# Sliding-window attention: per-task attention outputs split over the two halves of one PSUM bank, value matmuls issued in pairs, and output-projection waits per token tile

A Trainium2 kernel in raw Bass, reviewed for correctness before it was run.

## The reference

~~~python
import math
import jax, jax.numpy as jnp
from jax import lax
import numpy as np
D_MODEL = 1024
BATCH = 1
SEQ = 256
DEPTH = 2
N_MIXERS = 2
N_POOL_LAYERS = (DEPTH + 1) // 2
N_ATTN_LAYERS = DEPTH // 2
POOL_WINDOWS = (2, 4, 8, 16)
N_POOL_GROUPS = len(POOL_WINDOWS)
POOL_GROUP_DIM = D_MODEL // N_POOL_GROUPS
HEAD_DIM = 64
N_Q_HEADS = D_MODEL // HEAD_DIM
N_KV_HEADS = 4
GQA_GROUP = N_Q_HEADS // N_KV_HEADS
WINDOW = 128
BLOCK = 128
ROPE_THETA = 500000.0
ROT_DIM = HEAD_DIM // 4
D_FF = 2816
LN_EPS = 1e-5
DEEPNORM_ALPHA = (2 * DEPTH) ** 0.25
DEEPNORM_BETA = (8 * DEPTH) ** -0.25
NEG_INF = -1e30
kernel_name = "hybrid_pool_swa_sink_macaron_deepnorm"
def layer_norm(x, g, b):
    xf = x.astype(jnp.float32)
    mu = jnp.mean(xf, axis=-1, keepdims=True)
    xc = xf - mu
    var = jnp.mean(xc * xc, axis=-1, keepdims=True)
    y = xc * lax.rsqrt(var + LN_EPS) * g.astype(jnp.float32) + b.astype(jnp.float32)
    return y.astype(x.dtype)
def post_norm(x, sub, g, b):
    return layer_norm(DEEPNORM_ALPHA * x + sub, g, b)
def swiglu(x, w_gate, w_up, w_down):
    h = jax.nn.silu(x @ w_gate) * (x @ w_up)
    return h @ w_down
def pool_mixer(x, w, b, scale):
    B, S, D = x.shape
    xf = x.astype(jnp.float32)
    cs = jnp.pad(jnp.cumsum(xf, axis=1), ((0, 0), (1, 0), (0, 0)))
    csg = cs.reshape(B, S + 1, N_POOL_GROUPS, POOL_GROUP_DIM)
    t = jnp.arange(S)
    means = []
    for g, win in enumerate(POOL_WINDOWS):
        lo = jnp.maximum(t + 1 - win, 0)
        cnt = jnp.minimum(t + 1, win).astype(jnp.float32)
        seg = csg[:, 1:, g] - csg[:, lo, g]
        means.append(seg / cnt[None, :, None])
    pooled = jnp.stack(means, axis=2)
    u = (pooled - xf.reshape(B, S, N_POOL_GROUPS, POOL_GROUP_DIM)).astype(x.dtype)
    y = jnp.einsum('bsgc,gcd->bsgd', u, w).reshape(B, S, D) + b
    return y * scale
def rotary_tables(positions):
    inv_freq = ROPE_THETA ** (-jnp.arange(0, ROT_DIM, 2, dtype=jnp.float32) / ROT_DIM)
    ang = positions.astype(jnp.float32)[..., None] * inv_freq
    return jnp.cos(ang)[:, :, None, :], jnp.sin(ang)[:, :, None, :]
def apply_partial_rotary(t, cos, sin):
    tf = t.astype(jnp.float32)
    half = ROT_DIM // 2
    t1 = tf[..., :half]
    t2 = tf[..., half:ROT_DIM]
    rot = jnp.concatenate([t1 * cos - t2 * sin, t2 * cos + t1 * sin], axis=-1)
    return jnp.concatenate([rot, tf[..., ROT_DIM:]], axis=-1).astype(t.dtype)
def swa_sink_attention(x, cos, sin, w_qkv, b_qkv, sinks, w_o, b_o):
    B, S, D = x.shape
    nb = S // BLOCK
    qkv = x @ w_qkv + b_qkv
    q, k, v = jnp.split(qkv, [N_Q_HEADS * HEAD_DIM, (N_Q_HEADS + N_KV_HEADS) * HEAD_DIM], axis=-1)
    q = apply_partial_rotary(q.reshape(B, S, N_Q_HEADS, HEAD_DIM), cos, sin)
    k = apply_partial_rotary(k.reshape(B, S, N_KV_HEADS, HEAD_DIM), cos, sin)
    v = v.reshape(B, S, N_KV_HEADS, HEAD_DIM)
    q = q.reshape(B, nb, BLOCK, N_KV_HEADS, GQA_GROUP, HEAD_DIM)
    def band(t):
        t = t.reshape(B, nb, BLOCK, N_KV_HEADS, HEAD_DIM)
        prev = jnp.pad(t[:, :-1], ((0, 0), (1, 0), (0, 0), (0, 0), (0, 0)))
        return jnp.concatenate([prev, t], axis=2)
    kb, vb = band(k), band(v)
    s = jnp.einsum('bnqkgd,bnskd->bkgnqs', q, kb).astype(jnp.float32) * (HEAD_DIM ** -0.5)
    qi = jnp.arange(BLOCK)[:, None] + BLOCK
    kj = jnp.arange(2 * BLOCK)[None, :]
    diff = qi - kj
    in_win = (diff >= 0) & (diff < WINDOW)
    key_pos = jnp.arange(nb)[:, None, None] * BLOCK - BLOCK + kj[None]
    valid = in_win[None] & (key_pos >= 0)
    s = jnp.where(valid, s, NEG_INF)
    sink = sinks.astype(jnp.float32).reshape(N_KV_HEADS, GQA_GROUP)[None, :, :, None, None, None]
    m = jnp.maximum(jnp.max(s, axis=-1, keepdims=True), sink)
    p = jnp.exp(s - m)
    denom = jnp.sum(p, axis=-1, keepdims=True) + jnp.exp(sink - m)
    p = (p / denom).astype(x.dtype)
    o = jnp.einsum('bkgnqs,bnskd->bnqkgd', p, vb).reshape(B, S, N_Q_HEADS * HEAD_DIM)
    return o @ w_o + b_o
def setup_inputs(seed: int = 0) -> dict:
    key = jax.random.key(seed)
    ks = jax.random.split(key, 16)
    f32 = jnp.float32
    D, F = D_MODEL, D_FF
    QKV = (N_Q_HEADS + 2 * N_KV_HEADS) * HEAD_DIM
    x = jax.random.normal(ks[0], (BATCH, SEQ, D), f32)
    offs = jax.random.randint(ks[1], (BATCH, 1), 0, 1024, dtype=jnp.int32)
    positions = jnp.arange(SEQ, dtype=jnp.int32)[None, :] + offs
    ln_g = 1.0 + 0.02 * jax.random.normal(ks[2], (DEPTH, 3, D), f32)
    ln_b = 0.02 * jax.random.normal(ks[3], (DEPTH, 3, D), f32)
    ffn_w_gate = jax.random.normal(ks[4], (DEPTH, 2, D, F), f32) * D ** -0.5
    ffn_w_up = jax.random.normal(ks[5], (DEPTH, 2, D, F), f32) * D ** -0.5
    ffn_w_down = jax.random.normal(ks[6], (DEPTH, 2, F, D), f32) * (F ** -0.5 * DEEPNORM_BETA)
    pool_w = jax.random.normal(ks[7], (N_POOL_LAYERS, N_POOL_GROUPS, POOL_GROUP_DIM, POOL_GROUP_DIM), f32) * (POOL_GROUP_DIM ** -0.5 * DEEPNORM_BETA)
    pool_b = 0.01 * jax.random.normal(ks[8], (N_POOL_LAYERS, D), f32)
    pool_scale = 1.0 + 0.1 * jax.random.normal(ks[9], (N_POOL_LAYERS, D), f32)
    attn_w_qkv = jax.random.normal(ks[10], (N_ATTN_LAYERS, D, QKV), f32) * D ** -0.5
    attn_b_qkv = 0.01 * jax.random.normal(ks[11], (N_ATTN_LAYERS, QKV), f32)
    attn_sinks = 0.5 * jax.random.normal(ks[12], (N_ATTN_LAYERS, N_Q_HEADS), f32)
    attn_w_o = jax.random.normal(ks[13], (N_ATTN_LAYERS, N_Q_HEADS * HEAD_DIM, D), f32) * ((N_Q_HEADS * HEAD_DIM) ** -0.5 * DEEPNORM_BETA)
    attn_b_o = 0.01 * jax.random.normal(ks[14], (N_ATTN_LAYERS, D), f32)
    return {"x": x, "positions": positions, "ln_g": ln_g, "ln_b": ln_b,
            "ffn_w_gate": ffn_w_gate, "ffn_w_up": ffn_w_up, "ffn_w_down": ffn_w_down,
            "pool_w": pool_w, "pool_b": pool_b, "pool_scale": pool_scale,
            "attn_w_qkv": attn_w_qkv, "attn_b_qkv": attn_b_qkv, "attn_sinks": attn_sinks,
            "attn_w_o": attn_w_o, "attn_b_o": attn_b_o}
def reference(x, positions, ln_g, ln_b, ffn_w_gate, ffn_w_up, ffn_w_down,
              pool_w, pool_b, pool_scale,
              attn_w_qkv, attn_b_qkv, attn_sinks, attn_w_o, attn_b_o):
    cos, sin = rotary_tables(positions)
    for i in range(DEPTH):
        x = post_norm(x, 0.5 * swiglu(x, ffn_w_gate[i, 0], ffn_w_up[i, 0], ffn_w_down[i, 0]), ln_g[i, 0], ln_b[i, 0])
        j = i // N_MIXERS
        if i % N_MIXERS == 0:
            mix = pool_mixer(x, pool_w[j], pool_b[j], pool_scale[j])
        else:
            mix = swa_sink_attention(x, cos, sin, attn_w_qkv[j], attn_b_qkv[j], attn_sinks[j], attn_w_o[j], attn_b_o[j])
        x = post_norm(x, mix, ln_g[i, 1], ln_b[i, 1])
        x = post_norm(x, 0.5 * swiglu(x, ffn_w_gate[i, 1], ffn_w_up[i, 1], ffn_w_down[i, 1]), ln_g[i, 2], ln_b[i, 2])
    return x
_drawn_inputs = setup_inputs
def setup_inputs(seed=0):
    import zlib
    import numpy as np
    out = dict(_drawn_inputs(seed))
    spreads = {}
    factors = {'pool_b': 8.0, 'attn_b_qkv': 8.0, 'attn_sinks': 8.0, 'attn_b_o': 8.0}
    for name, (base, spread) in spreads.items():
        noise = np.random.default_rng([zlib.crc32(name.encode()), seed]).standard_normal(out[name].shape)
        drawn = base * np.exp(spread * noise) if base else spread * noise
        out[name] = __import__('jax').numpy.asarray(drawn.astype(out[name].dtype))
    for name, factor in factors.items():
        out[name] = (out[name] * factor).astype(out[name].dtype)
    return out
~~~

## The kernel before

This version passed the check below.

Parts that the change does not touch are left out, as marked.

~~~python
import math
from contextlib import ExitStack
import numpy as np
import concourse.bass as bass
from concourse import mybir
P = 128
D = 1024
S = 256
F = 2816
KT = D // P
TT = S // P
UNITS = F // P
FFNS = 4
HD = 64
NQ = 16
NKV = 4
ROT = 16
HALF = ROT // 2
THETA = 500000.0
WINDOWS = (2, 4, 8, 16)
GC = D // len(WINDOWS)
ALPHA = 4.0 ** 0.25
EPS = 1e-5
SCALE = HD ** -0.5
NEG = -1e30
LAST = 3
QKV_UNITS = 6
POOL_UNITS = 2
WO_UNITS = 8
RAW_UNITS = 1
FIRST = 2
WIDE = UNITS - 3
G0 = [0, UNITS, 2 * UNITS, 3 * UNITS + QKV_UNITS]
D0 = [0, UNITS + POOL_UNITS, 2 * UNITS + POOL_UNITS, 3 * UNITS + POOL_UNITS + WO_UNITS]
G_QKV = 3 * UNITS
D_POOL = UNITS
D_WO = 3 * UNITS + POOL_UNITS
X0 = [g - RAW_UNITS for g in G0]
X_QKV = G_QKV - RAW_UNITS
EXTRA = 2
G_SLOTS = 3
D_SLOTS = 4
T_EVENT = {1: 1, 2: 2, 3: 3, 4: 4}
SQUARED = {1: 1, 2: 1, 3: 1, 4: 1, 5: 0}
FFN_NORM = [0, 2, 3, 5]
FFN_EVENT = [0, 1, 2, 4]
QKV_EVENT = 3
def trunk_kernel(nc, x, positions, ln_g, ln_b, w_gate, w_up, w_down, pool_w, pool_b, pool_scale,
# ... lines 49 to 52 left out
    ALU = mybir.AluOpType
    ACT = mybir.ActivationFunctionType
    AX = mybir.AxisListType
    with ExitStack() as ctx:
        def sb(name, shape, dt=f32):
            return ctx.enter_context(nc.sbuf_tensor(name, shape, dt))
        def sem(name):
            return ctx.enter_context(nc.semaphore(name))
# ... lines 61 to 66 left out
        xT = sb("xT", [P, KT, 2, S], f32r)
        xT_hi, xT_lo = xT[:, :, 0, :], xT[:, :, 1, :]
        hT_hi = sb("hT_hi", [P, D_SLOTS, S], f32r)
        hT_lo = sb("hT_lo", [P, D_SLOTS, S], f32r)
# ... lines 71 to 89 left out
        sm = sb("sm", [P, 2, 6, 4])
        vd = sb("vd", [P, TT, NKV, HD])
        qT = sb("qT", [P, KT, S])
        kT = sb("kT", [P, NKV, S])
# ... lines 94 to 105 left out
        ps = ctx.enter_context(nc.psum_tensor("ps", [P, 8, 512], f32))
        ACC = [[ps[:, 2 * t + h, :] for h in range(2)] for t in range(TT)]
        WORK = 4
# ... lines 109 to 170 left out
        pT_ps = sem("pT_ps")
        pT_a = sem("pT_a")
        pT_v = sem("pT_v")
        oT_ps = sem("oT_ps")
        oT_hi_done = sem("oT_hi_done")
        oT_lo_done = sem("oT_lo_done")
        y_done = sem("y_done")
        out_done = sem("out_done")
        WO_AT = ((), (), (2, 3), (), (4, 5), (6,), (7,), ())
        K_PARTS, K_HALVES = ((0, 2), (2, 4), (4, 8)), ((0, 4), (4, 8))
        K_UP = ((0, 4), (4, 6), (6, 8))
        TASKS = [(g, n) for g in range(NKV) for n in range(TT)]
# ... lines 183 to 190 left out
        def pool_raw(j):
            return raw_d[:, (D_POOL // 2) % 2, j, :]
        def after(eng, s, value):
            if not isinstance(value, int) or value > 0:
                eng.wait_ge(s, value)
        def raw_unit(G, half):
# ... lines 197 to 216 left out
        def tokens_bank(t):
            return ps[:, WORK + 2 + t, :].rearrange("p (u m f) -> p u m f", u=2, m=2)
        def g_half(buf, slot, half):
            return buf[:, slot, half * 1024:(half + 1) * 1024].rearrange("p (k f) -> p k f", k=KT)
# ... lines 221 to 224 left out
        def unit_bank(u, m):
            return ps[:, WORK + 2 * (u % 2) + m, :]
        def x_bank(e, t, q):
            return ps[:, WORK + 2 * t + q, :] if e == QKV_EVENT else ACC[t][q]
        two_banks = ps[:, WORK:WORK + 2, :].rearrange("p b (h j) -> p (b h) j", h=2)
        rtmp = kx[:, 1024:1280].rearrange("p (a h j) -> p a h j", a=2, h=8)
        prevT = kx[:, 1280:1408].rearrange("p (a q) -> p a q", a=1)
        block = ctx.enter_context(nc.Block())
        @block.sync
        def _(sp):
# ... lines 235 to 240 left out
            def load_gate_up(f, c, it=0):
                C = G0[f] // 2 + c
# ... lines 243 to 249 left out
            def load_down(f, c, it=0):
                E = D0[f] // 2 + c
                after(sp, d_lo_done, d_count(2 * (E - 1)) + 4 * it)
                if E == D_POOL // 2 + 2:
                    sp.wait_ge(acc_done, 8)
                for m in range(2):
                    sp.dma_start(raw_d[:, E % 2, m, :], down_v[f, :, bass.ds(2 * c + m + 4 * it, 1), :].rearrange("p a d -> p (a d)")).then_inc(d_in[E % 2], 16)
            def load_d(E, srcs):
                after(sp, d_lo_done, d_count(2 * (E - 1)))
                for m, src in enumerate(srcs):
                    dst = raw_d[:, E % 2, m, :]
# ... lines 261 to 278 left out
            for f in range(FFNS):
# ... lines 280 to 292 left out
                if f == 2:
                    for i, j in enumerate((2, 0, 1)):
                        C = G_QKV // 2 + i
# ... lines 296 to 299 left out
                        if i < 2:
                            load_d(D_WO // 2 + i, [wo_v[:, 2 * i + m] for m in range(2)])
                    for i in range(2, 4):
                        load_d(D_WO // 2 + i, [wo_v[:, 2 * i + m] for m in range(2)])
                        if i == 2:
                            load_gate_up(3, 0)
# ... lines 306 to 380 left out
                    if n == 0:
                        if t == 1:
                            gp.wait_ge(xn_done, 2)
                        low_half(1, 1, t)
                    elif t == 0 and n in (2, 3):
                        low_half(*next_first(n - 1, 1), 1)
                    gp.wait_ge(stat_done, 2 * n + t + 1)
                    gp.tensor_tensor(rstd[:, t, 1:2], rstd[:, t, 0:1], mhalf[:, :], ALU.pow).then_inc(rstd_done, 1)
        def attention_act(act, g_split, d_split):
            def wo_split(k):
                d_split(D_WO + k)
            def duplicate(t):
                act.wait_ge(qkv_sb, t + 1)
                act.activation(kd[:, t, :, 1, :], kd[:, t, :, 0, :], ACT.Copy).then_inc(dup_done, 1)
            def transposed(c, t):
                act.wait_ge(qkT_ps, 2 * c + t + 1)
                bank = ps[:, (2 if c == 2 else WORK + 2) + t, :].rearrange("p (a s) -> p a s", a=4)
                if c == 0:
                    act.activation(kT[:, :, t * P:(t + 1) * P], bank, ACT.Copy).then_inc(qkT_done, 1)
                else:
                    act.activation(qT[:, 4 * c - 4:4 * c, t * P:(t + 1) * P], bank, ACT.Copy, scale=SCALE).then_inc(qkT_done, 1)
            def diag(i):
                g, n = TASKS[i]
                if n == 1:
                    act.wait_ge(s_done, i + 1)
                    after(act, pT_ps, i - 1)
                    act.activation(sc[i % 2][:, :, 0:P], two_banks[:, :, P:2 * P], ACT.Copy).then_inc(diag_done, 1)
            def exps(i):
                act.wait_ge(m_done, i + 1)
                for h in range(4):
                    ins = act.activation(sc[i % 2][:, h, :], sc[i % 2][:, h, :], ACT.Exp, bias=sm[:, i % 2, 1, h:h + 1],
                                         accum_out=sm[:, i % 2, 3, h:h + 1])
                ins.then_inc(e_done, 1)
            def pT_copy(i):
                if TASKS[i][1] == 0:
                    act.wait_ge(pT_ps, i + 1)
                    act.activation(pT0[:, :, :], ps[:, WORK + 2, :].rearrange("p (h q) -> p h q", h=4), ACT.Copy).then_inc(pT_a, 1)
            def o_hi(i):
                g, n = TASKS[i]
                act.wait_ge(oT_ps, i + 1)
                act.activation(xT_hi[:, 2 * g:2 * g + 2, n * P:(n + 1) * P], ps[:, WORK + 3, 0:2 * P].rearrange("p (a q) -> p a q", a=2),
                               ACT.Copy).then_inc(oT_hi_done, 1)
            g_split(None, 2)
            duplicate(0)
            g_split(None, 3)
            duplicate(1)
            wo_split(0)
            wo_split(1)
            g_split(None, 4)
            transposed(0, 0)
            transposed(0, 1)
            transposed(1, 0)
            g_split(None, 5)
            act.activation(sm[:, 0, 5, 0:1], mhalf[:, :], ACT.Exp)
            transposed(1, 1)
            exps(0)
            diag(1)
            for i in range(len(TASKS)):
                if i >= 1:
                    o_hi(i - 1)
                if i in (0, 2, 6):
                    pT_copy(i)
                if i == 2:
                    transposed(2, 1)
                if i + 1 < len(TASKS):
                    exps(i + 1)
                if i == 4:
                    pT_copy(i)
                if i + 2 < len(TASKS):
                    diag(i + 2)
                if i == 1:
                    transposed(2, 0)
                for k in WO_AT[i]:
                    wo_split(k)
                if i in (3, 4):
                    g_split(3, 0, halves=(i - 3,))
            g_split(3, 1)
            o_hi(len(TASKS) - 1)
            act.activation(sm[:, 0, 5, 0:1], mhalf[:, :], ACT.Silu)
        @block.scalar
        def _(act):
            def g_split(f, u, it=0, halves=(0, 1)):
                X, G, src = split_unit(f, u)
                if halves[0] == 0:
                    if f == 0 and u == 1:
                        for s in gate_in[0:3]:
                            act.wait_ge(s, 16)
                    elif f == 0 and u == 2:
                        act.wait_ge(gate_in[3], 16)
                    else:
                        act.wait_ge(g_in[(G // 2) % 2], 32 * (G // 4 + 1) + 32 * it)
                    if f is None:
                        after(act, g_used, G_QKV + (-1, -2, 0, 1, 3, 4)[u])
                    elif f == 0:
                        after(act, g_used, 0 if u < 3 else G - 1 + 4 * it)
                    else:
                        after(act, g_used, G0[f] + ((-1, -2, 0, 2) if f == 2 else (-1, 0, 0, 2))[u] if u < 4 else G - 1 + 4 * it)
                for half in halves:
                    if f == 0 and u in (1, 2) and half == 1:
# ... lines 480 to 483 left out
            def d_split(E, it=0):
                if E == 0:
                    act.wait_ge(unit0_in[0], 16)
                else:
                    act.wait_ge(d_in[(E // 2) % 2], 32 * (E // 4 + 1) + 32 * it)
                after(act, d_used, E - D_SLOTS + 1 + 4 * it)
                act.activation(d_hi[:, E % D_SLOTS, :], raw_d[:, (E // 2) % 2, E % 2, :], ACT.Copy).then_inc(d_hi_done, 1)
            def silu_of(f, u, it=0):
# ... lines 492 to 498 left out
            def low_of(f, u, it=0):
                act.wait_ge(g_used, G0[f] + u + 1 + 4 * it)
                both = ps[:, WORK + 2 * (u % 2):WORK + 2 * (u % 2) + 2, :]
                act.activation(gu[:, u % 2, :, :], both[:, :, S:2 * S], ACT.Copy).then_inc(low_done, 1)
            def h_hi_of(f, u, it=0):
                act.wait_ge(hf_done, UNITS * f + u + 1 + 4 * it)
                act.activation(hT_hi[:, (D0[f] + u) % D_SLOTS, :], hf[:, u % 2, :], ACT.Copy).then_inc(h_hi_done, 1)
            def unit(f, u, it=0):
                ahead = next_splits(f, u, it)
                if not direct(f, u):
                    low_of(f, u, it)
                    for a in ahead[0:1]:
# ... lines 511 to 551 left out
            def channel_major(e, between=None):
# ... lines 553 to 556 left out
                for t in range(TT):
                    for q in range(2):
                        if e == 0 and q == 0:
                            act.wait_ge(xf_lo_done, t + 1)
                        act.wait_ge(tr_done, 4 * e + 2 * t + q + 1)
                        act.activation(xT_hi[:, 4 * q:4 * q + 4, t * P:(t + 1) * P], x_bank(e, t, q).rearrange("p (k s) -> p k s", k=4),
                                       ACT.Copy).then_inc(x_hi_done, 1)
                    if t == 0 and between:
# ... lines 565 to 576 left out
            for f in range(FFNS):
# ... lines 578 to 593 left out
                if f == 0:
                    act.wait_ge(d_scaled, POOL_UNITS)
                    for t in range(TT):
                        for c in range(2):
                            act.wait_ge(u_done, 2 * t + c + 1)
                            act.activation(uT[t][:, 4 * c:4 * c + 4, :], ps[:, WORK + 2 * t + c, :].rearrange("p (k s) -> p k s", k=4),
                                           ACT.Copy).then_inc(u_sb, 1)
                    enter(1)
# ... lines 602 to 609 left out
        def rotary_tables(dve, link):
# ... lines 611 to 618 left out
            A = [ang[:, i] for i in range(8)]
# ... lines 620 to 637 left out
        def attention_dve(dve, link, g_split, d_split, residual_bias):
# ... lines 639 to 646 left out
            def chunk(c, t):
                dve.wait_ge(qkv_done, 2 * c + t + 1)
                src = ps[:, (2 * c + t) % 4, :]
                if c == 0:
                    as_heads = lambda v: v.rearrange("p (g d) -> p g d", g=NKV)
# ... lines 652 to 654 left out
                else:
                    lo = 512 * (c - 1)
                    flat, heads = q_sb[:, t, :], 8
                    v = flat.rearrange("p (h d) -> p h d", h=8)
                    if c == 2:
                        dve.wait_ge(qkT_ps, 2 + t + 1)
                    link(dve.tensor_tensor(flat, src, aux[:, lo:lo + 512], ALU.add))
                after(dve, qkv_sb, 2 * c + t)
                tmp = rtmp[:, :, 0:heads, :]
                rotate(v, tmp[:, 0], tmp[:, 1], heads, t).then_inc(qkv_sb, 1)
            def scores(i):
                g, n = TASKS[i]
                s = sc[i % 2]
                if n == 0:
                    dve.wait_ge(s_done, i + 1)
                    after(dve, pT_ps, i - 1)
                    ins = dve.tensor_tensor(s[:, :, 0:P], two_banks[:, :, 0:P], cst[:, 1:2, :].to_broadcast([P, 4, P]), ALU.add)
                else:
                    dve.wait_ge(diag_done, g + 1)
                    ins = dve.copy_predicated(s[:, :, 0:P], cst[:, 2:3, :].bitcast(i32).to_broadcast([P, 4, P]), two_banks[:, :, 0:P])
                ins.then_inc(s_sb, 1)
            def maxima(i):
                s = sc[i % 2]
                dve.wait_ge(s_sb, i + 1)
                dve.wait_ge(sink_in, i + 1)
                dve.tensor_reduce(sm[:, i % 2, 1, :], s[:, :, :], axis=AX.X, op=ALU.max, negate=True).then_inc(m_done, 1)
            def probabilities(i):
                st = sm[:, i % 2]
                dve.wait_ge(e_done, i + 1)
                link(dve.reciprocal(st[:, 0, :], st[:, 3, :]))
                dve.tensor_tensor(sc[i % 2][:, :, 0:P], sc[i % 2][:, :, 0:P], st[:, 0, :].rearrange("p (h a) -> p h a", a=1).to_broadcast([P, 4, P]), ALU.mult).then_inc(p_done, 1)
            def pT_masked(i):
                if TASKS[i][1] == 1:
                    dve.wait_ge(pT_ps, i + 1)
                    src = ps[:, WORK + 2, :].rearrange("p (h q) -> p h q", h=4)
                    dve.tensor_tensor(pT1[:, 1], src, cst[:, 3:4, :].to_broadcast([P, 4, P]), ALU.mult)
                    dve.tensor_tensor(pT1[:, 0], src, prevT[:, :, :].to_broadcast([P, 4, P]), ALU.mult).then_inc(pT_v, 1)
            def o_lo(i):
                g, n = TASKS[i]
                dve.wait_ge(oT_hi_done, i + 1)
                at = slice(2 * g, 2 * g + 2), slice(n * P, (n + 1) * P)
                dve.tensor_tensor(xT_lo[:, at[0], at[1]], ps[:, WORK + 3, 0:2 * P].rearrange("p (a q) -> p a q", a=2),
                                  xT_hi[:, at[0], at[1]].bitcast(f32), ALU.subtract).then_inc(oT_lo_done, 1)
            dve.wait_ge(sin_done, 1)
            link(dve.tensor_scalar(rot[:, :, 2, :], rot[:, :, 1, :], -1.0, None, ALU.mult))
            dve.wait_ge(aux_in, 48)
            dve.wait_ge(cst_in, 16)
            dve.wait_ge(x_lo_done, 4 * QKV_EVENT + 4)
            link(dve.tensor_scalar(prevT[:, 0, :], cst[:, 3, :], -1.0, 1.0, ALU.mult, ALU.add))
            chunk(0, 0)
            g_split(None, 2)
            chunk(0, 1)
            g_split(None, 3)
            d_split(D_WO)
            d_split(D_WO + 1)
            g_split(None, 4)
            dve.wait_ge(b_o_in, 16)
            chunk(1, 0)
            residual_bias(0, gb[:, 0, :])
            chunk(1, 1)
            g_split(None, 5, halves=(0,))
            scores(0)
            maxima(0)
            g_split(None, 5, halves=(1,))
            probabilities(0)
            scores(1)
            maxima(1)
            residual_bias(1, gb[:, 0, :])
            for i in range(len(TASKS)):
                if i >= 1:
                    o_lo(i - 1)
                if i == 6:
                    g_split(3, 0, halves=(1,))
                pT_masked(i)
                if TASKS[i][1] == 0:
                    if i + 2 < len(TASKS):
                        scores(i + 2)
                        maxima(i + 2)
                    probabilities(i + 1)
                    if i == 0:
                        chunk(2, 0)
                elif i == 1:
                    scores(3)
                    probabilities(2)
                    chunk(2, 1)
                    maxima(3)
                elif i + 2 < len(TASKS):
                    probabilities(i + 1)
                    scores(i + 2)
                    maxima(i + 2)
                for k in WO_AT[i]:
                    d_split(D_WO + k)
                if i == 3:
                    g_split(3, 0, halves=(0,))
            g_split(3, 1, halves=(0,))
            return lambda: o_lo(len(TASKS) - 1)
        @block.vector
        def _(dve):
            count = [0]
            def note(ins):
                count[0] += 1
                ins.then_inc(order, 1)
                return count[0]
            def link(ins):
                dve.wait_ge(order, note(ins))
            def g_split(f, u, it=0, halves=(0, 1)):
                X, G, src = split_unit(f, u)
                for half in halves:
                    dve.wait_ge(g_hi_done, 2 * X + half + 1 + 8 * it)
                    dve.tensor_tensor(g_half(g_lo, g_slot(f, u), half), src(G, half), g_half(g_hi, g_slot(f, u), half).bitcast(f32), ALU.subtract).then_inc(g_lo_done, 1)
# ... lines 765 to 767 left out
            def gate_up_sum(f, u, it=0):
                dve.wait_ge(low_done, WIDE * f + u + 4 * it)
                both = ps[:, WORK + 2 * (u % 2):WORK + 2 * (u % 2) + 2, :]
                dve.tensor_tensor(gu[:, u % 2, :, :], both[:, :, 0:S], gu[:, u % 2, :, :], ALU.add).then_inc(gu_done, 1)
            def h_of(f, u, it=0):
# ... lines 773 to 779 left out
            def unit(f, u, it=0):
                ahead = next_splits(f, u, it)
                if not direct(f, u):
                    gate_up_sum(f, u, it)
                    for a in ahead[0:1]:
# ... lines 785 to 823 left out
            HALVES = [slice(512 * h, 512 * (h + 1)) for h in range(2)]
# ... lines 825 to 891 left out
            def x_lo(e, t):
                for q in range(2):
                    dve.wait_ge(x_hi_done, 4 * e + 2 * t + q + 1)
                    at = slice(4 * q, 4 * q + 4), slice(t * P, (t + 1) * P)
                    dve.tensor_tensor(xT_lo[:, at[0], at[1]], x_bank(e, t, q).rearrange("p (k s) -> p k s", k=4), xT_hi[:, at[0], at[1]].bitcast(f32),
                                      ALU.subtract).then_inc(x_lo_done, 1)
            def residual_bias(t, bias):
# ... lines 899 to 945 left out
        def pool_pe(pe, last_down):
            def means(t, src, columns, first, last):
                for k in range(KT):
                    if k % 4 == 0 and t == src:
                        pe.wait_ge(xn_done, 2 * t + k // 4 + 1)
                    out_ = ps[:, WORK + 2 * t + k // 4, (k % 4) * P:(k % 4 + 1) * P]
                    ins = pe.matmul(out_, xn[:, src, k * P:(k + 1) * P], band[:, k // 2, columns:columns + P],
                                    start=first and k % 4 == 0, stop=last and k % 4 == 3)
# ... lines 954 to 965 left out
        def attention_pe(pe, three, down, transposes, last_down):
            ident = cst[:, 0, :]
            e = QKV_EVENT
            def qkv(c, half, t, used=False, part=None, d_counted=False, lows=range(4)):
                X, slot = X_QKV + 2 * c + half, g_slot(None, 2 * c + half)
                bank = ps[:, (2 * c + t) % 4, :]
                tok = slice(t * P, (t + 1) * P)
                if part != 1:
# ... lines 974 to 977 left out
                    for j in range(4):
# ... lines 979 to 981 left out
                        k = 4 * half + j
                        ins = pe.matmul(bank, xT_hi[:, k, tok], w_hi, start=k == 0, stop=False)
                        if j == 0 and (used or d_counted):
                            ins.then_inc(d_used if d_counted else g_used, 1)
                        pe.matmul(bank, xT_hi[:, k, tok], w_lo, start=False, stop=False)
                if part != 0:
                    if c == 0:
                        pe.wait_ge(x_lo_done, 4 * e + 2 * t + half + 1)
                    for j in lows:
                        k = 4 * half + j
                        last = pe.matmul(bank, xT_lo[:, k, tok], g_hi[:, slot, 512 * j:512 * (j + 1)], start=False, stop=k == KT - 1)
                    return last
            def to_channels(c, t, used=False):
                if c == 0:
                    pe.wait_ge(dup_done, t + 1)
                    pe.wait_ge(x_lo_done, 4 * e + 4)
                else:
                    pe.wait_ge(qkv_sb, 2 * c + t + 1)
                    if c == 1:
                        pe.wait_ge(qkT_done, t + 1)
                for j in range(4):
                    src = kd[:, t, j, :, :].rearrange("p e d -> p (e d)") if c == 0 else q_sb[:, t, P * j:P * (j + 1)]
                    last = pe.transpose(ps[:, (2 if c == 2 else WORK + 2) + t, P * j:P * (j + 1)], src, ident)
                    if j == 0 and used:
                        last.then_inc(g_used, 1)
                last.then_inc(qkT_ps, 1)
            def scores(i):
                g, n = TASKS[i]
                if i == 0:
                    pe.wait_ge(hf_done, 3 * UNITS)
                if i in (0, 1, 4, 5):
                    pe.wait_ge(qkT_done, {0: 3, 1: 4, 4: 5, 5: 6}[i])
                after(pe, s_sb, i)
                for a in range(2):
                    for e in range(2):
                        rows = slice(HD * e, HD * (e + 1))
                        last = pe.matmul(two_banks[:, 2 * e + a, 0:(n + 1) * P], qT[rows, 2 * g + a, n * P:(n + 1) * P],
                                         kT[rows, g, 0:(n + 1) * P], start=True, stop=True)
                last.then_inc(s_done, 1)
            def probs_T(i):
                if i == 0:
                    pe.wait_ge(qkT_done, 3)
                pe.wait_ge(p_done, i + 1)
                for h in range(4):
                    last = pe.transpose(ps[:, WORK + 2, P * h:P * (h + 1)], sc[i % 2][:, h, 0:P], ident)
                last.then_inc(pT_ps, 1)
            def values(i):
                g, n = TASKS[i]
                pe.wait_ge(pT_a if n == 0 else pT_v, g + 1)
                after(pe, oT_lo_done, i)
                if i == 0:
                    pe.wait_ge(qkT_done, 4)
                parts = [(vd[:, 0, g, :], pT0[:, :, :])] if n == 0 else [(vd[:, t, g, :], pT1[:, t]) for t in range(TT)]
                for j, (v, p) in enumerate(parts):
                    for e in range(2):
                        last = pe.matmul(ps[HD * e:HD * (e + 1), WORK + 3, 0:2 * P], v, p[:, 2 * e:2 * e + 2, :].rearrange("p a q -> p (a q)"),
                                         start=j == 0, stop=j == len(parts) - 1)
                        if i == 1 and j == 0 and e == 0:
                            last.then_inc(g_used, 1)
                last.then_inc(oT_ps, 1)
            def wo(k, ts=(0, 1), hs=(0, 1)):
                if ts[0] == 0:
                    pe.wait_ge(oT_lo_done, 2 * (k // 2) + (2 if ts[-1] == 1 else 1))
                    if k == 0:
                        pe.wait_ge(qkT_done, 6)
                else:
                    pe.wait_ge(oT_lo_done, 2 * (k // 2) + 2)
                down(D_WO + k, xT_hi[:, k, :], xT_lo[:, k, :], ts, k == 0, k == WO_UNITS - 1, hs=hs)
            transposes(e, 0)
            last_down(2)
            qkv(0, 0, 0, part=0, d_counted=True)
            qkv(0, 1, 0, part=0)
            qkv(0, 0, 0, part=1)
            qkv(0, 1, 0, part=1, lows=range(2))
            transposes(e, 1)
            qkv(0, 1, 0, part=1, lows=range(2, 4)).then_inc(qkv_done, 1)
            qkv(0, 0, 1).then_inc(g_used, 1)
            qkv(0, 1, 1).then_inc(qkv_done, 1)
            qkv(1, 0, 0, used=True)
            qkv(1, 0, 1).then_inc(g_used, 1)
            qkv(1, 1, 0).then_inc(qkv_done, 1)
            to_channels(0, 0)
            qkv(1, 1, 1).then_inc(qkv_done, 1)
            to_channels(0, 1, used=True)
            to_channels(1, 0)
            qkv(2, 0, 0)
            scores(0)
            to_channels(1, 1)
            qkv(2, 0, 1).then_inc(g_used, 1)
            scores(1)
            qkv(2, 1, 0, part=0)
            probs_T(0)
            scores(2)
            qkv(2, 1, 0, part=1).then_inc(qkv_done, 1)
            values(0)
            scores(3)
            probs_T(1)
            qkv(2, 1, 1).then_inc(qkv_done, 1)
            to_channels(2, 0)
            values(1)
            scores(4)
            probs_T(2)
            to_channels(2, 1)
            values(2)
            wo(0)
            for i in range(3, len(TASKS)):
                if i + 2 < len(TASKS):
                    scores(i + 2)
                probs_T(i)
                if i < 6:
                    wo(i - 2)
                else:
                    wo(4, (i - 6,))
                if i == 7:
                    for h in range(2):
                        for k in (6, 7):
                            wo(k, (0,), hs=(h,))
                values(i)
                if i == 6:
                    wo(5, (0,))
            wo(5, (1,))
            for h in range(2):
                for k in range(6, 8 - h):
                    wo(k, (1,), hs=(h,))
        @block.tensor
        def _(pe):
            ident = cst[:, 0, :]
            def three(out_, l_hi, l_lo, r_hi, r_lo, start, stop):
                pe.matmul(out_, l_hi, r_hi, start=start, stop=False)
                pe.matmul(out_, l_hi, r_lo, start=False, stop=False)
                return pe.matmul(out_, l_lo, r_hi, start=False, stop=stop)
            def raw_gate():
                for part, (k0, k1) in enumerate(K_PARTS):
                    pe.wait_ge(gate_in[part], 16)
                    if part != 1:
                        pe.wait_ge((xf_lo_done, xf_up_done)[k0 // 4], 2)
                    for k in range(k0, k1):
                        pe.matmul(unit_bank(0, 0)[:, 0:S], raw_unit(0, 0)[:, k, :], xf[:, :, k, :], start=k == 0, stop=k == KT - 1)
            def raw_up():
                pe.wait_ge(up_low_in, 16)
                for k in range(KT):
                    if k == 4:
                        pe.wait_ge(g_in[0], 32)
                    last = pe.matmul(unit_bank(0, 1)[:, 0:S], raw_unit(0, 1)[:, k, :], xf[:, :, k, :], start=k == 0, stop=k == KT - 1)
                last.then_inc(g_used, 1)
            def gate_up_tokens(f, t, part=None):
                e, first = FFN_EVENT[f], g_slot(f, 0)
                out_, tok = ps[:, WORK + 2 + t, :], slice(t * P, (t + 1) * P)
                w_hi, w_lo = (b[:, first:EXTRA + 1:EXTRA - first, :].rearrange("p u (m k f) -> p u m k f", m=2, k=KT) for b in (g_hi, g_lo))
                if t == 0 and part == 0:
                    pe.wait_ge(g_lo_done, 2 * (X0[f] + 2))
                for k in range(KT if part != 1 else 0):
                    if k % 4 == 0:
                        pe.wait_ge(x_hi_done, 4 * e + 2 * t + k // 4 + 1)
                    ins = pe.matmul(out_, xT_hi[:, k, tok], w_hi[:, :, :, k, :], start=k == 0, stop=False)
                    if f > 1 and t == 0 and k == 0:
                        ins.then_inc(d_used, 1)
                    pe.matmul(out_, xT_hi[:, k, tok], w_lo[:, :, :, k, :], start=False, stop=False)
                for k in range((KT - 2) * (part == 1), KT - 2 * (part == 0)):
                    if k % 4 == 0:
                        pe.wait_ge(x_lo_done, 4 * e + 2 * t + k // 4 + 1)
                    last = pe.matmul(out_, xT_lo[:, k, tok], w_hi[:, :, :, k, :], start=False, stop=k == KT - 1)
                if part == 1:
                    last.then_inc(tokens_done, 1)
# ... lines 1146 to 1152 left out
            def gate_up(f, u, it=0, ms=(0, 1)):
# ... lines 1154 to 1158 left out
                for m in ms:
                    if f == 0 and u in (1, 2):
                        pe.wait_ge(g_lo_done, 2 * X + m + 1)
                    for k in range(KT):
                        w_hi, w_lo = g_half(g_hi, slot, m)[:, k, :], g_half(g_lo, slot, m)[:, k, :]
                        bank = unit_bank(u, m)
                        if direct(f, u):
                            last = three(bank[:, 0:S], w_hi, w_lo, xT_hi[:, k, :], xT_lo[:, k, :], k == 0, k == KT - 1)
                            continue
                        if k == 0:
                            pe.matmul(bank, w_hi, xT[:, k, :, :], start=True, stop=False)
                        last = pe.matmul(bank[:, S:2 * S], w_lo, xT_hi[:, k, :], start=False, stop=False)
                        if k > 0:
                            last = pe.matmul(bank, w_hi, xT[:, k, :, :], start=False, stop=k == KT - 1)
                if ms[-1] == 1:
                    last.then_inc(g_used, 1)
            def down(E, l_hi, l_lo, ts, first, final, it=0, hs=(0, 1)):
                if ts[0] == 0:
                    pe.wait_ge(d_lo_done, d_count(E) + 1 + 4 * it)
                for t in ts:
                    for h in hs:
                        w_hi, w_lo = (b[:, E % D_SLOTS, 512 * h:512 * (h + 1)] for b in (d_hi, d_lo))
                        tok = slice(t * P, (t + 1) * P)
                        last = three(ACC[t][h], l_hi[:, tok], l_lo[:, tok], w_hi, w_lo, first, final)
                        if final:
                            last.then_inc(acc_done, 1)
                if not final and ts[-1] == TT - 1 and hs[-1] == 1:
                    last.then_inc(d_used, 1)
            def ffn_down(f, u, ts=(0, 1), it=0, hs=(0, 1)):
                if ts[0] == 0:
                    pe.wait_ge(h_lo_done, UNITS * f + u + 1 + 4 * it)
                if u == 0:
                    pe.wait_ge(x_lo_done, 4 * FFN_EVENT[f] + 4)
                E = D0[f] + u
                final = u == UNITS - 1
                down(E, hT_hi[:, E % D_SLOTS, :], hT_lo[:, E % D_SLOTS, :], ts, u == 0, final, it, hs)
            def last_down(f):
                ffn_down(f, UNITS - 1, (1,), hs=(1,))
            def transposes(e, t, used=0):
                for q in range(2):
# ... lines 1199 to 1208 left out
            for f in range(FFNS):
# ... lines 1210 to 1215 left out
                elif f == 3:
                    down(D_WO + 7, xT_hi[:, 7, :], xT_lo[:, 7, :], (1,), False, True, hs=(1,))
                if f == 0:
                    transposes(e, 1)
# ... lines 1220 to 1243 left out
                gate_up(f, last_u + 2)
                ffn_down(f, last_u + 1, (0,), hs=(0,))
                gate_up(f, last_u + 3)
                ffn_down(f, last_u + 1, (0,), hs=(1,))
                for u in (last_u + 2, last_u + 3):
                    for h in range(2):
                        ffn_down(f, u, (0,), hs=(h,))
                for h in range(2):
                    for u in range(last_u, UNITS - h):
                        ffn_down(f, u, (1,), hs=(h,))
                if f == 0:
                    pool_pe(pe, last_down)
                if f == 2:
                    attention_pe(pe, three, down, transposes, last_down)
                if f == 3:
                    last_down(f)
_INS = ["x", "positions", "ln_g", "ln_b", "ffn_w_gate", "ffn_w_up", "ffn_w_down", "pool_w", "pool_b", "pool_scale",
# ... lines 1261 to 1273 left out
def kernel(**inputs):
# ... lines 1275 to 1279 left out
    for name, a in named:
        a = np.ascontiguousarray(a)
        arrays[f"in_{name}"] = a
        args.append(nc.dram_tensor(f"in_{name}", a.shape, mybir.dt.from_np(a.dtype), kind="ExternalInput").ap())
    args.append(nc.dram_tensor("out_y", (1, S, D), mybir.dt.float32, kind="ExternalOutput").ap())
# ... lines 1285 to 1288 left out
~~~

## The change

The change lets the two token-tile tasks of a KV head keep their attention outputs side by side, block 0 in columns 0:256 and block 1 in columns 256:512 of bank `WORK + 3`. The second task's value matmuls then need not wait for the first task's output to be evacuated. For the middle heads the tensor engine runs both value products back to back after more independent work, and the scalar and vector engines evacuate them as a pair one trip later. `wo` waits for each token tile separately, so its first half can start earlier.

~~~diff
--- before.py
+++ after.py
@@ -417,9 +417,9 @@
                     act.activation(pT0[:, :, :], ps[:, WORK + 2, :].rearrange("p (h q) -> p h q", h=4), ACT.Copy).then_inc(pT_a, 1)
             def o_hi(i):
                 g, n = TASKS[i]
                 act.wait_ge(oT_ps, i + 1)
-                act.activation(xT_hi[:, 2 * g:2 * g + 2, n * P:(n + 1) * P], ps[:, WORK + 3, 0:2 * P].rearrange("p (a q) -> p a q", a=2),
+                act.activation(xT_hi[:, 2 * g:2 * g + 2, n * P:(n + 1) * P], ps[:, WORK + 3, 2 * P * n:2 * P * (n + 1)].rearrange("p (a q) -> p a q", a=2),
                                ACT.Copy).then_inc(oT_hi_done, 1)
             g_split(None, 2)
             duplicate(0)
             g_split(None, 3)
@@ -435,9 +435,11 @@
             transposed(1, 1)
             exps(0)
             diag(1)
             for i in range(len(TASKS)):
-                if i >= 1:
+                if i >= 1 and i not in (3, 5):
+                    if i in (4, 6):
+                        o_hi(i - 2)
                     o_hi(i - 1)
                 if i in (0, 2, 6):
                     pT_copy(i)
                 if i == 2:
@@ -692,9 +694,9 @@
             def o_lo(i):
                 g, n = TASKS[i]
                 dve.wait_ge(oT_hi_done, i + 1)
                 at = slice(2 * g, 2 * g + 2), slice(n * P, (n + 1) * P)
-                dve.tensor_tensor(xT_lo[:, at[0], at[1]], ps[:, WORK + 3, 0:2 * P].rearrange("p (a q) -> p a q", a=2),
+                dve.tensor_tensor(xT_lo[:, at[0], at[1]], ps[:, WORK + 3, 2 * P * n:2 * P * (n + 1)].rearrange("p (a q) -> p a q", a=2),
                                   xT_hi[:, at[0], at[1]].bitcast(f32), ALU.subtract).then_inc(oT_lo_done, 1)
             dve.wait_ge(sin_done, 1)
             link(dve.tensor_scalar(rot[:, :, 2, :], rot[:, :, 1, :], -1.0, None, ALU.mult))
             dve.wait_ge(aux_in, 48)
@@ -720,9 +722,11 @@
             scores(1)
             maxima(1)
             residual_bias(1, gb[:, 0, :])
             for i in range(len(TASKS)):
-                if i >= 1:
+                if i >= 1 and i not in (3, 5):
+                    if i in (4, 6):
+                        o_lo(i - 2)
                     o_lo(i - 1)
                 if i == 6:
                     g_split(3, 0, halves=(1,))
                 pT_masked(i)
@@ -1021,33 +1025,33 @@
             def probs_T(i):
                 if i == 0:
                     pe.wait_ge(qkT_done, 3)
                 pe.wait_ge(p_done, i + 1)
+                if i in (3, 5):
+                    pe.wait_ge(pT_a, i // 2 + 1)
                 for h in range(4):
                     last = pe.transpose(ps[:, WORK + 2, P * h:P * (h + 1)], sc[i % 2][:, h, 0:P], ident)
                 last.then_inc(pT_ps, 1)
             def values(i):
                 g, n = TASKS[i]
                 pe.wait_ge(pT_a if n == 0 else pT_v, g + 1)
-                after(pe, oT_lo_done, i)
+                after(pe, oT_lo_done, i - n)
                 if i == 0:
                     pe.wait_ge(qkT_done, 4)
                 parts = [(vd[:, 0, g, :], pT0[:, :, :])] if n == 0 else [(vd[:, t, g, :], pT1[:, t]) for t in range(TT)]
                 for j, (v, p) in enumerate(parts):
                     for e in range(2):
-                        last = pe.matmul(ps[HD * e:HD * (e + 1), WORK + 3, 0:2 * P], v, p[:, 2 * e:2 * e + 2, :].rearrange("p a q -> p (a q)"),
+                        last = pe.matmul(ps[HD * e:HD * (e + 1), WORK + 3, 2 * P * n:2 * P * (n + 1)], v, p[:, 2 * e:2 * e + 2, :].rearrange("p a q -> p (a q)"),
                                          start=j == 0, stop=j == len(parts) - 1)
                         if i == 1 and j == 0 and e == 0:
                             last.then_inc(g_used, 1)
                 last.then_inc(oT_ps, 1)
             def wo(k, ts=(0, 1), hs=(0, 1)):
-                if ts[0] == 0:
-                    pe.wait_ge(oT_lo_done, 2 * (k // 2) + (2 if ts[-1] == 1 else 1))
-                    if k == 0:
+                for t in ts:
+                    if k == 0 and t == 0:
                         pe.wait_ge(qkT_done, 6)
-                else:
-                    pe.wait_ge(oT_lo_done, 2 * (k // 2) + 2)
-                down(D_WO + k, xT_hi[:, k, :], xT_lo[:, k, :], ts, k == 0, k == WO_UNITS - 1, hs=hs)
+                    pe.wait_ge(oT_lo_done, 2 * (k // 2) + t + 1)
+                    down(D_WO + k, xT_hi[:, k, :], xT_lo[:, k, :], (t,), k == 0, k == WO_UNITS - 1, hs=hs)
             transposes(e, 0)
             last_down(2)
             qkv(0, 0, 0, part=0, d_counted=True)
             qkv(0, 1, 0, part=0)
@@ -1081,9 +1085,8 @@
             values(1)
             scores(4)
             probs_T(2)
             to_channels(2, 1)
-            values(2)
             wo(0)
             for i in range(3, len(TASKS)):
                 if i + 2 < len(TASKS):
                     scores(i + 2)
@@ -1095,9 +1098,12 @@
                 if i == 7:
                     for h in range(2):
                         for k in (6, 7):
                             wo(k, (0,), hs=(h,))
-                values(i)
+                if i in (3, 5):
+                    values(i - 1)
+                if i != 4:
+                    values(i)
                 if i == 6:
                     wo(5, (0,))
             wo(5, (1,))
             for h in range(2):
~~~

## The check

The check is the build for the chip, then a run in the instruction-level simulator with its race detector on. The run must end, and the outputs must be finite and agree with the reference within bounds. The ways it can end:

A. it passes
B. a data race: two accesses to the same memory (SBUF, PSUM or DRAM) that nothing orders, a PSUM bank conflict among them
C. a semaphore race: a wait that different increments can meet, or an increment or clear that is not ordered with a wait and can change what the wait sees
D. deadlock or hang: instructions wait on each other for ever, whether the build finds the cycle, the simulator stops, or the run times out
E. NaN or inf turns up in an output or on the way
F. wrong values: finite, but they differ from the reference by more than the check allows
G. a read of memory that was never written or still holds another tile's data, or an access out of bounds
H. the build refuses the kernel: no space, an operand or instruction that the hardware rules do not allow, or a check of the builder such as low-precision accumulation
I. the chip stops the program with an error

## The review, before the run

`TASKS[i]` is `(i // 2, i % 2)`, so `n` is the parity of `i`.

**Deadlock.** The new PE order is as follows:
- `wo(0)`.
- Trip 3: `scores(5)`, `probs_T(3)`, `wo(1)`, `values(2)`, `values(3)`.
- Trip 4: `scores(6)`, `probs_T(4)`, `wo(2)`.
- Trip 5: `scores(7)`, `probs_T(5)`, `wo(3)`, `values(4)`, `values(5)`.
- Trips 6 and 7 run one `values` each.

`values(3)` needs `pT_v` 2 from `pT_masked(3)`, which DVE issues in its trip 3 before `o_lo(2)`. `wo(2)` needs `oT_lo_done` 3 and 4, from DVE trip 4 after ACT trip 4. Neither depends on `wo(2)`. `d_split(D_WO + 6)` needs `wo(2)` used, and ACT reaches it in trip 5. No cycle found.

**Bank 6 and the probability buffers.**
- `probs_T(3)` and `probs_T(5)` overwrite what `pT_copy(2)` and `pT_copy(4)` read. The new `pe.wait_ge(pT_a, i // 2 + 1)` gives 2 and 3, which is right.
- `probs_T(4)` and `probs_T(6)` follow `values(3)` and `values(5)`, which waited on `pT_v`.
- `pT0` is rewritten by `pT_copy(4)` after `pT_ps` 5. `probs_T(4)` is after `values(2)` on PE, so this is safe.
- `pT1` is rewritten by `pT_masked(5)` after `pT_ps` 6, which follows `values(3)`. Safe.

**`wo` counts.** Chunk `k`, tile `t` is produced by task `2 * (k // 2) + t`, so the wait for `2 * (k // 2) + t + 1` is exact. `d_lo_done` is still awaited at `t == 0`. `d_used` is still incremented once, at `t == 1`. The `qkT_done` 6 wait still precedes both ACC tiles.

**Layout.** Writer, `o_hi` and `o_lo` all use `2 * P * n:2 * P * (n + 1)`, which stays within 512 columns. A `start=True` in the second half clears written bits over the bank, but task `n = 0` is a closed group and its data stays. `scores` already puts two started groups in one bank.

**Bank 7 (`WORK + 3`), the least trusted place.** The old `after(pe, oT_lo_done, i)` kept PE out of the bank until both readers of the previous task had finished. The new `after(pe, oT_lo_done, i - n)` drops that for odd tasks.
- `values(1)`: there is no `oT_lo_done` wait, but `pT_v` 1 comes from `pT_masked(1)`. That follows `o_lo(0)` on DVE, which waited for `o_hi(0)`. Ordered.
- `values(7)`: `wo(6, (0,))` already waited for `oT_lo_done` 7. Ordered.
- `values(3)`: it waits only for `oT_lo_done >= 2` and `pT_v >= 2`, and runs directly after `values(2)`. ACT's `o_hi(2)` waits only for `oT_ps >= 3`, which `values(2)` supplies. ACT's earlier waits (`s_done` 6, `pT_ps` 4, `g_used` 71) are all met before `values(2)`. So ACT reads columns 0:256 of bank 7 on all 128 partitions while PE writes columns 256:512, and no semaphore orders the two. `o_lo(2)` on DVE is likewise not ordered against `values(3)`.
- `values(5)` against `o_hi(4)`: the same, since `oT_ps >= 5` does not cover `values(5)`.

The overlap is likely in time as well. After `probs_T(3)` PE has twelve 512-column matmuls of `wo(1)`, while ACT has `diag(5)` and half a `g_split`. ACT is probably already waiting when `values(2)` signals.

The columns are disjoint, so the bytes do not clash. But the Trainium skill's "PSUM — Partial Sum Buffer" page says a TensorE write and a ScalarE or VectorE access to one bank and 32-partition quadrant collide even at disjoint columns, so ordering must be per bank. Making `o_hi(2)` and `o_hi(4)` wait for the pair's second increment would close it. The remaining doubt is whether the detector works per bank or per byte. The visible code of the earlier version keeps engines apart per bank, so it offers no counterexample.

**Numerics.** The arithmetic is unchanged.

A 20%, B 71%, C 1%, D 3%, E 1%, F 1%, G 1%, H 1%, I 1%

Forecast: B

## The result

The version failed with a data race.

~~~text
PsumBankConflict: PSUM bank conflict (core 0): Activation READ(ps) and the earlier PE WRITE(ps) both use PSUM bank 7, partitions 0-31, and nothing orders them: the earlier instruction is PE instruction #3267 and engine Activation is only synchronized with PE instructions through #3264. Two engines may not access one 2048-byte PSUM bank within the same 32-partition quadrant at the same time, reads included and whether or not their bytes overlap (here partitions 0-63 on PE and 0-127 on Activation): the bank is one single-ported RAM per partition and the hardware does not arbitrate. On trn2 the NEFF runs to completion and NRT reports TRAINIUM_NC_ERROR_TYPE_PSUM_COLLISION (NRT_EXEC_COMPLETED_WITH_ERR, code 1004), a colliding read can return corrupted data and a colliding Activation or DVE write is mostly dropped; measured for every pairing of a PE write, an Activation read or write and a DVE read or write in one block, clean across quadrants and across banks. Order the two with a semaphore wait, or put them on different banks. (neuron-cc's scheduler fences such pairs, in a pass concourse does not run; Tile serializes the accesses to each PSUM bank.)
Prior Instruction I-4578 :  PE Matmult out=[dt.float32@ps_set+3840:[[4096, 64], [1, 256]]] in=[dt.float32@gb_set+1536:[[2048, 128], [1, 256]], dt.float32@vd_set+320:[[512, 128], [1, 64]]] start_tensor_calc=False stop_tensor_calc=True tile_size=(128, 64) tile_position=(0, 0) 
Current Instruction I-1171 : ACT Activation wait:S[oT_ps]>=3 out=[dt.float32r@xT_set+1024:[[4096, 128], [512, 2], [1, 128]]] in=[dt.float32@ps_set+3584:[[4096, 128], [1, 256]], 0, 1, 0] func=ActivationFunctionType.Copy  update:S[oT_hi_done]++1
~~~

## The repair

A later version passed the same check. Against the failing version:

~~~diff
--- before.py
+++ after.py
@@ -174,18 +174,19 @@
         oT_ps = sem("oT_ps")
         oT_hi_done = sem("oT_hi_done")
         oT_lo_done = sem("oT_lo_done")
         y_done = sem("y_done")
         out_done = sem("out_done")
         WO_AT = ((), (), (2, 3), (), (4, 5), (6,), (7,), ())
         K_PARTS, K_HALVES = ((0, 2), (2, 4), (4, 8)), ((0, 4), (4, 8))
         K_UP = ((0, 4), (4, 6), (6, 8))
         TASKS = [(g, n) for g in range(NKV) for n in range(TT)]
+        PAIRED = (3, 5)
         def ln_scale(n):
             return aux[:, 0:D] if n == 1 else gb[:, 0, :]
         def ln_offset(n):
             return kx[:, 0:D] if n == 1 else aux[:, 0:D] if n == 4 else gb[:, 1, :]
         def square_count(n):
             return sum(m <= n for m in SQUARED)
         def d_count(E):
             return E - (POOL_UNITS if E > D_POOL else 0)
         def pool_raw(j):
@@ -380,18 +381,23 @@
                 for t in range(TT):
                     if n == 0:
                         if t == 1:
                             gp.wait_ge(xn_done, 2)
                         low_half(1, 1, t)
                     elif t == 0 and n in (2, 3):
                         low_half(*next_first(n - 1, 1), 1)
                     gp.wait_ge(stat_done, 2 * n + t + 1)
                     gp.tensor_tensor(rstd[:, t, 1:2], rstd[:, t, 0:1], mhalf[:, :], ALU.pow).then_inc(rstd_done, 1)
+        def o_views(i):
+            n = TASKS[i][1]
+            both = slice(0 if i in PAIRED else n * P, (n + 1) * P)
+            src = ps[:, WORK + 3, 2 * both.start:2 * both.stop]
+            return both, src.rearrange("p (n a q) -> p n a q", a=2, q=P)
         def attention_act(act, g_split, d_split):
             def wo_split(k):
                 d_split(D_WO + k)
             def duplicate(t):
                 act.wait_ge(qkv_sb, t + 1)
                 act.activation(kd[:, t, :, 1, :], kd[:, t, :, 0, :], ACT.Copy).then_inc(dup_done, 1)
             def transposed(c, t):
                 act.wait_ge(qkT_ps, 2 * c + t + 1)
                 bank = ps[:, (2 if c == 2 else WORK + 2) + t, :].rearrange("p (a s) -> p a s", a=4)
@@ -412,39 +418,37 @@
                                          accum_out=sm[:, i % 2, 3, h:h + 1])
                 ins.then_inc(e_done, 1)
             def pT_copy(i):
                 if TASKS[i][1] == 0:
                     act.wait_ge(pT_ps, i + 1)
                     act.activation(pT0[:, :, :], ps[:, WORK + 2, :].rearrange("p (h q) -> p h q", h=4), ACT.Copy).then_inc(pT_a, 1)
             def o_hi(i):
                 g, n = TASKS[i]
                 act.wait_ge(oT_ps, i + 1)
-                act.activation(xT_hi[:, 2 * g:2 * g + 2, n * P:(n + 1) * P], ps[:, WORK + 3, 2 * P * n:2 * P * (n + 1)].rearrange("p (a q) -> p a q", a=2),
-                               ACT.Copy).then_inc(oT_hi_done, 1)
+                both, src = o_views(i)
+                act.activation(xT_hi[:, 2 * g:2 * g + 2, both].rearrange("p a (n q) -> p n a q", q=P), src, ACT.Copy).then_inc(oT_hi_done, 2 if i in PAIRED else 1)
             g_split(None, 2)
             duplicate(0)
             g_split(None, 3)
             duplicate(1)
             wo_split(0)
             wo_split(1)
             g_split(None, 4)
             transposed(0, 0)
             transposed(0, 1)
             transposed(1, 0)
             g_split(None, 5)
             act.activation(sm[:, 0, 5, 0:1], mhalf[:, :], ACT.Exp)
             transposed(1, 1)
             exps(0)
             diag(1)
             for i in range(len(TASKS)):
                 if i >= 1 and i not in (3, 5):
-                    if i in (4, 6):
-                        o_hi(i - 2)
                     o_hi(i - 1)
                 if i in (0, 2, 6):
                     pT_copy(i)
                 if i == 2:
                     transposed(2, 1)
                 if i + 1 < len(TASKS):
                     exps(i + 1)
                 if i == 4:
                     pT_copy(i)
@@ -688,21 +692,21 @@
             def pT_masked(i):
                 if TASKS[i][1] == 1:
                     dve.wait_ge(pT_ps, i + 1)
                     src = ps[:, WORK + 2, :].rearrange("p (h q) -> p h q", h=4)
                     dve.tensor_tensor(pT1[:, 1], src, cst[:, 3:4, :].to_broadcast([P, 4, P]), ALU.mult)
                     dve.tensor_tensor(pT1[:, 0], src, prevT[:, :, :].to_broadcast([P, 4, P]), ALU.mult).then_inc(pT_v, 1)
             def o_lo(i):
                 g, n = TASKS[i]
                 dve.wait_ge(oT_hi_done, i + 1)
-                at = slice(2 * g, 2 * g + 2), slice(n * P, (n + 1) * P)
-                dve.tensor_tensor(xT_lo[:, at[0], at[1]], ps[:, WORK + 3, 2 * P * n:2 * P * (n + 1)].rearrange("p (a q) -> p a q", a=2),
-                                  xT_hi[:, at[0], at[1]].bitcast(f32), ALU.subtract).then_inc(oT_lo_done, 1)
+                both, src = o_views(i)
+                lo, hi = (x[:, 2 * g:2 * g + 2, both].rearrange("p a (n q) -> p n a q", q=P) for x in (xT_lo, xT_hi))
+                dve.tensor_tensor(lo, src, hi.bitcast(f32), ALU.subtract).then_inc(oT_lo_done, 2 if i in PAIRED else 1)
             dve.wait_ge(sin_done, 1)
             link(dve.tensor_scalar(rot[:, :, 2, :], rot[:, :, 1, :], -1.0, None, ALU.mult))
             dve.wait_ge(aux_in, 48)
             dve.wait_ge(cst_in, 16)
             dve.wait_ge(x_lo_done, 4 * QKV_EVENT + 4)
             link(dve.tensor_scalar(prevT[:, 0, :], cst[:, 3, :], -1.0, 1.0, ALU.mult, ALU.add))
             chunk(0, 0)
             g_split(None, 2)
             chunk(0, 1)
@@ -718,20 +722,18 @@
             scores(0)
             maxima(0)
             g_split(None, 5, halves=(1,))
             probabilities(0)
             scores(1)
             maxima(1)
             residual_bias(1, gb[:, 0, :])
             for i in range(len(TASKS)):
                 if i >= 1 and i not in (3, 5):
-                    if i in (4, 6):
-                        o_lo(i - 2)
                     o_lo(i - 1)
                 if i == 6:
                     g_split(3, 0, halves=(1,))
                 pT_masked(i)
                 if TASKS[i][1] == 0:
                     if i + 2 < len(TASKS):
                         scores(i + 2)
                         maxima(i + 2)
                     probabilities(i + 1)
~~~

## Which parts matter

Each of these was run through the same check:

- only the part of the repair at lines 440 to 441 (from `if i in (4, 6):`) of the failing version: deadlocked ("DeadlockException: Deadlock detected! / simulate(): machine quiescent with 42 timeline(s) still parked — deadlock: /   core 0 I-1187: parked on DeviceAcquire { device: Engine { engine: Activation, component: WAIT_STAGE }, role: OTHER, parts: DeviceParts { mask: 65535, mode: 0 } }")
- the repair without its part at lines 421 to 422 (from `act.activation(xT_hi[:, 2 * g:2 * g + 2, n * P:(n + 1) * P], ps[:, WOR`) of the failing version: deadlocked ("DeadlockException: Deadlock detected! / simulate(): machine quiescent with 13 timeline(s) still parked — deadlock: /   core 0 I-1187: parked on DeviceAcquire { device: Engine { engine: Activation, component: WAIT_STAGE }, role: OTHER, parts: DeviceParts { mask: 65535, mode: 0 } }")
- the repair without its part at lines 697 to 699 (from `at = slice(2 * g, 2 * g + 2), slice(n * P, (n + 1) * P)`) of the failing version: deadlocked ("DeadlockException: Deadlock detected! / simulate(): machine quiescent with 38 timeline(s) still parked — deadlock: /   core 0 I-1192: parked on SemWait { wait: SyncWait { sync_type: semaphore, id: 162, ant_name: Some("s_done"), wait_mode: sem_ge_imm, wait_value: Some(8), wait_reg: None }, receive_overhead_ns: 4 }")
- the repair without its part at lines 727 to 728 (from `if i in (4, 6):`) of the failing version: failed with a data race ("RaceCondition: Single-core race (core 0) / WRITE(xT) without proper synchronization with prior op WRITE(xT) which is DVE instruction #584, but this WRITE is only synchronized with DVE instructions through #581. / Prior Instruction I-2254 : DVE TensorTensor wait:S[oT_hi_done]>=3 out=[dt.float32r@xT_set+1280:[[4096, 128], [512, 2], [1, 128]]] in=[dt.float32@ps_set+3584:[[4096, 128], [1, 256]], dt.float32@xT_set+1024:[[4096, 128], [512, 2], [1, 128]]] op=AluOpType.subtract  update:S[oT_lo_done]++1")
- only the part of the repair at lines 183 to 183 (from `def ln_scale(n):`) of the failing version: failed with a data race, as before
- only the part of the repair at lines 727 to 728 (from `if i in (4, 6):`) of the failing version: failed with a data race, as before

## Why

**The fault.** The change put the outputs of two tasks side by side in bank `WORK + 3`, which is bank 7. It also let the odd task's value matmuls start before the even task's output had been read.

Two edits combine. `after(pe, oT_lo_done, i - n)` drops the wait that used to hold `values(3)` until `o_lo(2)` was done. The PE loop then runs `values(i - 1)` and `values(i)` back to back for `i in (3, 5)`. On ACT, `o_hi(2)` still waits only for `oT_ps` at 3, which the last matmul of `values(2)` supplies.

**The message.**
- The current instruction waits for `S[oT_ps]>=3`, reads `ps_set+3584` (bank 7, columns 0:256) and writes `xT_set+1024`. With 512 elements per `k`, that is `k = 2`, so `g = 1`, `n = 0`. It is `o_hi(2)`.
- The prior instruction writes `ps_set+3840`, which is bank 7, columns 256:512. It takes its weights from `vd_set+320`, which is 256 + 64, so `t = 1`, `g = 1`. Its 64 output columns start at tile position (0, 0), so it is the `e = 0`, `j = 1` matmul of `values(3)`, the third of four.
- That makes #3265 its first matmul and #3264 the last of `values(2)`, exactly as far as ACT is synchronized.

The columns are disjoint, but the checker orders engines per bank and 32-partition quadrant. `values(5)` against `o_hi(4)` has the same shape. The run stopped before reaching it.

**A second gap in the same lines.** `o_lo(2)` waits for `oT_hi_done` 3, while ACT goes on to `o_hi(3)`. Nothing orders that DVE read against that ACT read of bank 7. No run reached it.

**What cures it.** For tasks 3 and 5, one ACT instruction and one DVE instruction now evacuate both halves, each incrementing by 2. The separate calls for tasks 2 and 4 go.
- `o_hi(3)` waits for `oT_ps` 4, after the last write.
- `o_lo(3)` waits for `oT_hi_done` 4, after the ACT read.
- `values(4)` waits for `oT_lo_done` 4.

Bank 7 then has one engine at a time, so this orders the accesses rather than silencing the check.

**What the part runs show.** The four edits to bodies and calls belong together.
- Dropping only ACT's extra calls deadlocks, and so does keeping the old `o_hi` body. `oT_hi_done` stops at 3, and DVE's `o_lo(3)` in trip 4 waits for 4. PE stands at `wo(2)` in trip 4, whose tile 1 needs `oT_lo_done` 4. The next increment of `oT_hi_done` is ACT's `o_hi(5)` in trip 6, which needs `values(5)`, later on PE than `wo(2)`.
- Keeping the old `o_lo` body leaves `oT_lo_done` at 3. PE stops at `wo(2)`, tile 1, in trip 4, and the next increment is DVE's `o_lo(5)` in trip 6. DVE's trip 5 `pT_masked(5)` needs `probs_T(5)`, which follows `wo(2)` on PE. The printed `s_done` wait for 8 fits ACT's `diag(7)` in trip 5, which waits for PE's `scores(7)`, also after `wo(2)`.
- Keeping DVE's extra calls makes `o_lo(2)` and the merged `o_lo(3)` both write block 0's `xT_lo` bytes, and the wait between them, on `oT_hi_done`, does not order the second write after the first. `xT_set+1280` is `k = 2`, low half, `n = 0`.
- Dropping only DVE's extra calls leaves the first conflict standing.

The `PAIRED` line alone changes nothing; it is only a name. The new `pT_a` wait in `probs_T`, the `wo` rewrite and the PE order stay in the repaired version that passed, so they did not have to be undone.

**Not settled.** No run tries later waits without the merge.

## On a chip

Yes, if the two accesses overlap in time: the Trainium skill's "PSUM — Partial Sum Buffer" page reports that a TensorE write and a ScalarE read of one bank and quadrant raise `PSUM_COLLISION` even at disjoint columns. The run completes with status 1004, and colliding reads mostly return wrong data. The tool's message gives the same code and says that a colliding read can return corrupted data; how often the two would overlap in this kernel is not shown.

## The review in hindsight

The review named the right place and the right letter. The deciding step was to walk the four odd tasks one by one and ask what still orders PE after the earlier readers. It found cover for `values(1)` through `pT_v` and for `values(7)` through `wo(6, (0,))`, and none for `values(3)` and `values(5)`. It then read `oT_ps >= 3` as covering `values(2)` only, which the message confirms with #3264. It left open whether the detector works per bank or per byte; the run settles that as per bank.

One real flaw lies in its remedy: "Making `o_hi(2)` and `o_hi(4)` wait for the pair's second increment would close it." With that wait, `o_lo(2)` still waits only for `oT_hi_done` 3, while ACT moves straight on to `o_hi(3)`. A DVE read and an ACT read of bank 7 stay unordered, and the bank rule includes reads against reads (this remedy was not run). The adjacent ACT calls `o_hi(i - 2)` and `o_hi(i - 1)`, set beside `dve.wait_ge(oT_hi_done, i + 1)`, show it. The review had compared `o_lo(2)` with `values(3)` only.

## What to carry to other kernels

When a PSUM bank is split between two producers so that a wait can be dropped, check order per bank and quadrant for every pair of engines, readers against readers included; disjoint columns do not help. For each dropped wait, list what it ordered transitively: here it kept the next write, and through it the next ACT read, behind the previous DVE read. If evacuations are merged, change the increments and the number of calls on every engine together, since the part runs deadlocked or raced when one was left behind.
